# A change to a kernel

A Trainium2 kernel in Tile. Each change is traced through the code before it is run; then its result is given, and at the end why.

## The inputs

From the reference program:

~~~python
D_MODEL = 1024
BATCH = 1
SEQ = 256
DEPTH = 2
CHUNK = 64
Q_BLOCK = 128
ROPE_THETA = 10000.0
RMS_EPS = 1e-6
D_FF = 2816
DA_HEADS = 4
DA_HEAD_DIM = 64
DA_V_DIM = 2 * DA_HEAD_DIM
DA_WIDTH = DA_HEADS * DA_V_DIM
ML_HEADS = 4
ML_QK_DIM = 64
ML_V_DIM = 128
ML_WIDTH = ML_HEADS * ML_V_DIM
ML_CONV = 4
ML_QK_COLS = 2 * ML_HEADS * ML_QK_DIM
MIX_WIDTH = DA_WIDTH + ML_WIDTH
COLS = (DA_HEADS * 2 * DA_HEAD_DIM, DA_HEADS * 2 * DA_HEAD_DIM, DA_WIDTH,
        ML_QK_COLS, ML_WIDTH, ML_WIDTH, 2 * ML_HEADS)
SPLIT_IDX = tuple(int(s) for s in np.cumsum(COLS)[:-1])
IN_COLS = int(sum(COLS))
kernel_name = 'hybrid_diffattn_mlstm_macaron'
_drawn_inputs = setup_inputs
def setup_inputs(seed: int = 0) -> dict:
    key = jax.random.key(seed)
    ks = jax.random.split(key, 13)
    f32 = jnp.float32
    x = jax.random.normal(ks[0], (BATCH, SEQ, D_MODEL), f32)
    ffn_w_in = jax.random.normal(ks[1], (DEPTH, 2, D_MODEL, 2 * D_FF), f32) * D_MODEL ** -0.5
    ffn_w_out = jax.random.normal(ks[2], (DEPTH, 2, D_FF, D_MODEL), f32) * D_FF ** -0.5
    norm_gains = 1.0 + 0.05 * jax.random.normal(ks[3], (DEPTH, 6, D_MODEL), f32)
    mix_w_in = jax.random.normal(ks[4], (DEPTH, D_MODEL, IN_COLS), f32) * D_MODEL ** -0.5
    mix_w_out = jax.random.normal(ks[5], (DEPTH, MIX_WIDTH, D_MODEL), f32) * MIX_WIDTH ** -0.5
    da_lambda = 0.1 * jax.random.normal(ks[6], (DEPTH, 4, DA_HEAD_DIM), f32)
    da_subln_g = 1.0 + 0.05 * jax.random.normal(ks[7], (DEPTH, DA_V_DIM), f32)
    ml_conv_w = jax.random.normal(ks[8], (DEPTH, ML_CONV, ML_QK_COLS), f32) * ML_CONV ** -0.5
    ml_conv_b = 0.01 * jax.random.normal(ks[9], (DEPTH, ML_QK_COLS), f32)
    ml_gate_b = jnp.concatenate([
        0.1 * jax.random.normal(ks[10], (DEPTH, ML_HEADS), f32),
        jax.random.uniform(ks[11], (DEPTH, ML_HEADS), f32, minval=3.0, maxval=6.0)], axis=-1)
    ml_norm_g = 1.0 + 0.05 * jax.random.normal(ks[12], (DEPTH, ML_V_DIM), f32)
    return {'x': x, 'ffn_w_in': ffn_w_in, 'ffn_w_out': ffn_w_out, 'norm_gains': norm_gains,
            'mix_w_in': mix_w_in, 'mix_w_out': mix_w_out, 'da_lambda': da_lambda,
            'da_subln_g': da_subln_g, 'ml_conv_w': ml_conv_w, 'ml_conv_b': ml_conv_b,
            'ml_gate_b': ml_gate_b, 'ml_norm_g': ml_norm_g}
def setup_inputs(seed=0):
    import zlib
    import numpy as np
    out = dict(_drawn_inputs(seed))
    spreads = {}
    factors = {'ml_conv_b': 7.249}
    for name, (base, spread) in spreads.items():
        noise = np.random.default_rng([zlib.crc32(name.encode()), seed]).standard_normal(out[name].shape)
        drawn = base * np.exp(spread * noise) if base else spread * noise
        out[name] = __import__('jax').numpy.asarray(drawn.astype(out[name].dtype))
    for name, factor in factors.items():
        out[name] = (out[name] * factor).astype(out[name].dtype)
    return out
~~~

## The kernel

This version passes the check below. Parts that the changes do not touch are left out, as marked.

~~~python
import contextlib
import math
import numpy as np
import concourse.bass as bass
from concourse import mybir
F32 = mybir.dt.float32
F32R = mybir.dt.float32r
AF = mybir.ActivationFunctionType
ALU = mybir.AluOpType
AX = mybir.AxisListType
PSUM = bass.MemoryType.PSUM
P = 128
D = 1024
S = 256
NT = S // P
L = 2
DFF = 2816
NC_FF = DFF // 256
KT = D // P
CH = P
EPS = 1e-6
BIG = -1.0e30
DEFER = 3
TURN = 2
AHEAD = 2
AT = (0, 2, 6, 6, 7, 22, 24, 24, 24, 24, 36, 40, 24, 46, 34, 50, 43, 52, 52, 57, 61, 60, 61, 67, 67, 69, 71, 78, 74, 74, 78, 84)
FIRST = """W6 V3 T000 T001 A000 A001 B000 B001 W1 V1 T002 T003 H00 L00 A002 A003 B002 B003 W1 V1 M000 H01 L01
    T100 T101 T102 T103 M001 H02 L02 A100 A101 B100 B101 A102 A103 B102 B103 M002 H03 L03
    T010 T011 T012 T013 M100 A010 A011 B010 B011 A012 A013 B012 B013 T110 T111 T112 T113 M101 M102 M003 M103
    H10 L10 A110 A111 B110 B111 H11 L11 A112 A113 B112 B113 M010 M110 M011 M111 H12 L12 M012 M112 H13 L13 M013 M113"""
SCRATCH = 1024
FILL = 896
CFILL = 384
PIECES_FFN = 3 * NC_FF
MIX_GROUPS = (1536, 0, 512, 2048, 1024, 2560)
PIECES_MIX = 2 * len(MIX_GROUPS) + 4
PIECES_LAYER = 2 * PIECES_FFN + PIECES_MIX
C1 = (("wg", (L, KT, 8)), ("rope", (2, NT, 64)), ("convw", (L, 4, 4)), ("convb", (L, 4)),
      ("gda", (L,)), ("gml", (L,)), ("gateb", (L, 8)))
def _lam_init(l):
    return 0.8 - 0.6 * math.exp(-0.3 * l)
def _pack(inp):
# ... lines 43 to 48 left out
    def ffn(at, l, f):
        a = w_in[l, f].reshape(2, 4, P, 2, NC_FF, 256)
        a = a.transpose(4, 0, 2, 1, 3, 5).reshape(NC_FF, 2, P, 2048)
        b = w_out[l, f].reshape(NC_FF, 2, P, D).transpose(0, 2, 1, 3).reshape(NC_FF, P, 2048)
        order = [a[0, 0], a[0, 1]]
        for c in range(1, NC_FF):
            order += [a[c, 0], a[c, 1], b[c - 1]]
        for piece in order + [b[NC_FF - 1]]:
            w[at] = piece
            at += 1
    for l in range(L):
        at = l * PIECES_LAYER
        ffn(at, l, 0)
        at += PIECES_FFN
        for n, lo in enumerate(MIX_GROUPS):
            a = m_in[l][:, lo:lo + 512].reshape(2, 4, P, 512).transpose(0, 2, 1, 3)
            w[at + 2 * n:at + 2 * n + 2] = a.reshape(2, P, 2048)
        at += 2 * len(MIX_GROUPS)
        w[at:at + 4] = m_out[l].reshape(4, 2, P, D).transpose(0, 2, 1, 3).reshape(4, P, 2048)
        ffn(at + 4, l, 1)
# ... lines 69 to 79 left out
    inv = (f32(10000.0) ** (-np.arange(0, 64, 2, dtype=f32) / f32(64))).astype(f32)
    ang = np.arange(S, dtype=f32)[:, None] * inv[None, :]
    cos, sin = np.cos(ang).astype(f32), np.sin(ang).astype(f32)
    rope = np.stack([np.concatenate([cos, cos], 1), np.concatenate([-sin, sin], 1)])
    s = np.arange(P)[:, None]
    j = np.arange(P)[None, :]
    mask = np.where((s // CH == j // CH) & (s <= j), 0.0, BIG).astype(f32)
    first = (np.arange(S) % CH == 0)
    scan = np.stack([np.where(first, 0.0, 1.0), np.where(first, BIG, 0.0)]).astype(f32)
    def everywhere(v):
        return np.broadcast_to(np.asarray(v).reshape(1, -1), (P, np.asarray(v).size))
# ... lines 91 to 99 left out
    arrays["c1"] = np.concatenate([parts[n].reshape(P, -1) for n, _ in C1], 1)
    arrays["mask"] = mask
    arrays["scan"] = np.ascontiguousarray(np.broadcast_to(scan.reshape(1, 512), (100, 512)))
    return arrays
class _Trunk:
    def __init__(self, tc, a, out, pools):
        self.tc, self.nc, self.a, self.out = tc, tc.nc, a, out
        self.const, self.wr, self.wl, self.wh, self.tr, self.k2, self.k4, self.ded, self.hp, self.sm, self.ps = pools
        self.piece_at = 0
        self.n = 0
        self.turns = []
        self.halves = 0
        self.both = [None, None]
        self.lend = True
    def name(self, s):
        self.n += 1
        return f"{s}_{self.n}"
    TAGS = {"kwn": ("kwn", 1), "aT0": ("aT0", 1), "aT1": ("aT1", 1)}
    for _n in ("nat", "ra", "rb", "rv", "tmp", "y", "so", "xg"):
        TAGS[_n] = ("ev", 5)
    def t2(self, nm, shape=(P, 512), dt=F32):
        tag, bufs = self.TAGS.get(nm, ("k2", 4))
        return self.k2.tile(list(shape), dt, tag=tag, bufs=bufs, name=self.name(nm))
    def t4(self, nm, shape):
        return self.k4.tile(list(shape), F32, tag="k4", name=self.name(nm))
    def small(self, nm, shape, bufs=None):
        return self.sm.tile(list(shape), F32, tag=nm, name=self.name(nm))
    def junk_tile(self, n=512):
        return self.k2.tile([P, n], mybir.dt.bfloat16, tag="junk", bufs=2, name=self.name("junk"))
    def bank(self, tag, shape=(P, 512)):
        return self.ps.tile(list(shape), F32, tag=tag, name=self.name(tag))
    def bank_pin(self, shape=(P, 512)):
        return self.ps.tile(list(shape), F32, tag="pin", bufs=2, name=self.name("pin"))
    def bank_tr(self, shape=(P, 512)):
        return self.ps.tile(list(shape), F32, tag="ptr", bufs=2, name=self.name("ptr"))
    def bank_bk(self, shape=(P, 512)):
        return self.ps.tile(list(shape), F32, tag="bk", bufs=4, name=self.name("bk"))
    def constants(self):
        t = self.const.tile([P, P + L * 3 * KT], F32, name="c_0")
        self.nc.scalar.dma_start(t, self.a["c0"])
        self.ident, self.gpre = t[:, 0:P], t[:, P:]
    def constants_mix(self):
        nc, a = self.nc, self.a
        c1 = self.const.tile([P, sum(math.prod(v) for _, v in C1)], F32, name="c_1")
        self.after(nc.sync.dma_start(c1, a["c1"]), [self.load])
        at = 0
        for name, shape in C1:
            n = math.prod(shape)
            dims = " ".join("abc"[:len(shape)])
            v = c1[:, at:at + n].rearrange(f"p ({dims}) -> p {dims}", **dict(zip("abc", shape)))
            setattr(self, name, v)
            at += n
        self.scan = self.const.tile([100, 2, S], F32, name="c_scan")
        self.after(nc.sync.dma_start(self.scan.rearrange("p a b -> p (a b)"), a["scan"]), [self.load])
        for l in range(L):
            nc.gpsimd.tensor_scalar(self.gda[:, l:l + 1], self.gda[:, l:l + 1], 1.0 - _lam_init(l), None, op0=ALU.mult)
        nc.gpsimd.tensor_scalar(self.gml, self.gml, 0.5, None, op0=ALU.mult)
        self.wgc = self.const.tile([P, L, KT, 16], F32R, name="c_wgc")
        ia = nc.scalar.activation(self.wgc[:, :, :, 0:8], self.wg, AF.Copy)
        iv = nc.vector.tensor_tensor(self.wgc[:, :, :, 8:16], self.wg, self.wgc[:, :, :, 0:8].bitcast(F32), op=ALU.subtract)
        mraw = self.t2("mraw", (P, P))
        self.after(nc.sync.dma_start(mraw, a["mask"]), [self.load])
        self.mask = self.const.tile([P, P], F32R, name="c_mask")
        self.identr = self.const.tile([P, P], F32R, name="c_identr")
        nc.scalar.activation(self.mask, mraw, AF.Copy)
        self.after(nc.scalar.activation(self.identr, self.ident, AF.Copy), [ia])
        lamv = self.t2("lamv", (P, L, 4, 64))
        self.after(nc.sync.dma_start(lamv.rearrange("p l a b -> p l (a b)"), a["lam"].partition_broadcast(P)), [self.load])
        prod = self.t2("lamp", (P, L, 2, 64))
        nc.vector.tensor_tensor(prod, lamv[:, :, 0::2, :], lamv[:, :, 1::2, :], op=ALU.mult)
        sums = self.const.tile([P, L, 2], F32, name="c_lams")
        nc.vector.tensor_reduce(sums, prod, axis=AX.X, op=ALU.add)
        self.lamsum = sums
        self.neglam = self.const.tile([P, L], F32, name="c_neglam")
        self.g2 = self.ded.tile([P, NT, 2, 4, 32], F32, name="g2")
        nc.gpsimd.memset(self.g2, 0.0)
        self.hot = self.const.tile([100, 4], F32, name="c_hot")
        ih = nc.vector.tensor_reduce(self.hot, self.ident[0:100].rearrange("p (a b) -> p b a", a=4)[:, 0:4, :], axis=AX.X,
                                     op=ALU.add)
        self.after(ih, [iv])
        self.ul = self.ded.tile([100, S], F32R, name="ul")
# ... lines 181 to 183 left out
        self.md = self.ded.tile([100, NT, 4, P], F32R, name="md")
        nc.gpsimd.memset(self.md.bitcast(F32), 0.0)
        for t in range(NT):
            i = nc.scalar.activation(self.md[0:36, t], self.hot[0:36].unsqueeze(2).broadcast_to([36, 4, P]), AF.Copy)
            self.after(i, [ia])
        self.hotp = self.const.tile([P, 2, P], F32R, name="c_hotp")
# ... lines 190 to 192 left out
        self.qk = self.ded.tile([P, 4, S], F32, name="qk")
        self.qd = self.ded.tile([P, 2, CH], F32, name="qd")
        self.vx = self.ded.tile([P, NT, 4, P + 1], F32, name="vx")
        self.wt = self.ded.tile([P, NT, 2, 2, P], F32, name="wt")
        nc.gpsimd.memset(self.vx, 1.0)
        self.xpad = self.ded.tile([P, 4, S + 3], F32, name="xpad")
        nc.gpsimd.memset(self.xpad[:, :, 0:3], 0.0)
        self.ex = self.ded.tile([P, 2, CH], F32, name="ex")
        self.eh = self.ded.tile([P, CH], F32R, name="eh")
        for v in (self.ex, self.eh.bitcast(F32)):
            nc.gpsimd.memset(v, 0.0)
        self.gT = self.ded.tile([P, NT, P], F32, name="gT")
        nc.gpsimd.memset(self.gT, 0.0)
    def after(self, ins, others):
        for o in others:
            self.tc.add_manual_dep(ins.ins, o.ins.name, mybir.DependencyInfo(
                mybir.DependencyClass.NoSync, mybir.DependencyReason.DATA), reason="turn")
    def table(self, name, last=None):
        self.loaded = self.nc.scalar.preload_act_table_set(name)
        self.after(self.loaded, self.users + ([last] if last else []))
        self.users = []
    def func(self, *args, **kw):
        i = self.nc.scalar.activation(*args, **kw)
        self.after(i, [self.loaded])
        self.users.append(i)
        return i
    def piece(self):
        parts = self.begin_piece()
        return [parts(), parts()]
# ... lines 222 to 227 left out
        def part():
            j = next(js)
            lo, hi = self.half_tiles(i, j)
            ia = nc.scalar.activation(hi, raw[:, j], AF.Copy)
            iv = nc.vector.tensor_tensor(lo, raw[:, j], hi.bitcast(F32), op=ALU.subtract)
            for oa, ov in self.turns.pop(0) if self.turns else ():
                self.after(ia, [oa] if oa else [])
                self.after(iv, [ov] if ov else [])
            return hi, lo
        return part
    def half_tiles(self, i, j):
        pools = (self.k4, "k4", self.k4, "k4") if self.lend and self.halves % 10 in (2, 5, 8) else (self.wl, "wl", self.wh, "wh")
        self.halves += 1
        return [pools[n].tile([P, 1024], F32R, tag=pools[n + 1], name=f"{nm}_{i}_{j}") for n, nm in ((0, "wl"), (2, "wh"))]
    def raw_tile(self, i):
        return self.wr.tile([P, 2, 1024], F32, tag="wr", name=f"wr_{i}")
    def start(self):
        nc, a = self.nc, self.a
        sp, act = nc.sync, nc.scalar
        def load_x(q, t, hf, c=slice(0, 512)):
            q.dma_start(self.x[t][:, hf * 512 + c.start:hf * 512 + c.stop], a["x"][t, hf][:, c])
        def load_w(q, i, k, n=1):
            if k == 0:
                self.early[i] = self.raw_tile(i)
            q.dma_start(self.early[i].rearrange("p a b -> p (a b)")[:, k * 512:(k + n) * 512].rearrange("p (k c) -> p k c", k=n),
                        a["w"][i].rearrange("a b -> (a b)").rearrange("(k p c) -> p k c", k=4, p=P)[:, k:k + n])
# ... lines 254 to 264 left out
        load_w(sp, 1, 2, 2)
    def first_chunk(self, pins, xT):
        nc = self.nc
        ptr, th, tl, hi, lo = {}, {}, {}, {}, {}
        def T(t, hf, k):
            if k % 2 == 0:
                bank = (self.bank_pin if hf else self.bank_bk)((P, 4, P)) if k else self.bank_tr((P, 4, P))
                for j in range(k, k + 2):
                    ptr[t, hf, j] = bank[:, j, :]
            if k == 0:
                th[t, hf], tl[t, hf] = self.operand(hf, t, t == 0)
                xT[t].append((th[t, hf], tl[t, hf]))
            at = (4 * hf + k) * P
            nc.tensor.transpose(ptr[t, hf, k], self.x[t][:, at:at + P], self.ident)
        def gain(hf, k):
            return self.gpre[:, 4 * hf + k:4 * hf + k + 1]
        def A(t, hf, k):
            nc.scalar.activation(th[t, hf][:, k], ptr[t, hf, k], AF.Copy, scale=gain(hf, k))
        def B(t, hf, k):
            nc.vector.scalar_tensor_tensor(tl[t, hf][:, k], ptr[t, hf, k], gain(hf, k), th[t, hf][:, k].bitcast(F32),
                                           op0=ALU.mult, op1=ALU.subtract)
        def raw(i, k):
            return self.early[i].rearrange("p a b -> p (a b)")[:, k * 512:(k + 1) * 512]
        def H(i, k):
            if k % 2 == 0:
                lo[i, k // 2], hi[i, k // 2] = self.half_tiles(i, k // 2)
            self.cast = nc.scalar.activation(self.cols({k // 2: (hi[i, k // 2], lo[i, k // 2])}, k)[0], raw(i, k), AF.Copy)
        def L(i, k):
            wh, wl = self.cols({k // 2: (hi[i, k // 2], lo[i, k // 2])}, k)
            self.split = nc.vector.tensor_tensor(wl, raw(i, k), wh.bitcast(F32), op=ALU.subtract)
        def M(t, i, k):
            wh, wl = self.cols({k // 2: (hi[i, k // 2], lo[i, k // 2])}, k)
            xh, xl = th[t, i][:, k], tl[t, i][:, k]
            start, stop = (i, k) == (0, 0), (i, k) == (1, 3)
            nc.tensor.matmul(pins[t], xh, wh, start=start, stop=False)
            nc.tensor.matmul(pins[t], xl, wh, start=False, stop=False)
            nc.tensor.matmul(pins[t], xh, wl, start=False, stop=stop)
        ops = dict(T=T, A=A, B=B, H=H, L=L, M=M, W=self.warm, V=lambda n: self.warm(n, P))
        for step in FIRST.split():
            ops[step[0]](*(int(c) for c in step[1:]))
    def warm(self, n, cols=512):
        bank = self.bank_bk()
        one = self.nc.const_aps.tensor(1.0, (P, 1), mybir.dt.bfloat16)
        for _ in range(n):
            self.nc.tensor.matmul(bank[:, 0:cols], one.broadcast_to([P, P]), one.broadcast_to([P, cols]), start=True, stop=True)
    @staticmethod
    def cols(piece, k):
        c = slice((k % 2) * 512, (k % 2) * 512 + 512)
        hi, lo = piece[k // 2]
        return hi[:, c], lo[:, c]
    def mm3(self, ps, xh, xl, wh, wl, start, stop):
        mm = self.nc.tensor.matmul
        mm(ps, xh, wh, start=start, stop=False)
        mm(ps, xh, wl, start=False, stop=False)
        mm(ps, xl, wh, start=False, stop=stop)
    def operand(self, part, t, new):
        if new:
            self.both[part] = self.tr.tile([P, 4, 2 * NT, P], F32R, tag="both", name=self.name("both"))
        return self.both[part][:, :, t, :], self.both[part][:, :, NT + t, :]
    def rsqrt(self, ss, width=1):
        r = self.small(f"rs{width}", (P, width))
        self.nc.gpsimd.tensor_tensor(r, ss, self.half[:, :width], op=ALU.pow)
        return r
    def prenorm(self, t, gi):
        return [self.prenorm_half(t, gi, hf) for hf in range(2)]
    def prenorm_half(self, t, gi, hf):
        nc, x = self.nc, self.x[t]
        ptr = self.bank_tr((P, 4, P))
        for k in range(4):
            nc.tensor.transpose(ptr[:, k, :], x[:, (4 * hf + k) * P:(4 * hf + k + 1) * P], self.ident)
        xg = self.t2("xg", (P, 4, P))
        th, tl = self.operand(hf, t, t == 0)
        gcol = self.gpre[:, gi * KT + 4 * hf:gi * KT + 4 * hf + 4]
        nc.vector.tensor_tensor(xg, ptr, gcol.unsqueeze(2).broadcast_to([P, 4, P]), op=ALU.mult)
        ia = nc.scalar.activation(th, xg, AF.Copy)
        iv = nc.vector.tensor_tensor(tl, xg, th.bitcast(F32), op=ALU.subtract)
        self.last = (ia, iv)
        return th, tl
    def square(self, t, hf, ss):
        return self.nc.scalar.activation(self.junk_tile(), self.x[t][:, hf * 512:hf * 512 + 512], AF.Square,
                                         scale=1.0 / 32, accum_out=ss[:, hf:hf + 1])
    def rstd(self, t):
        ss = self.small("ss", (P, 2))
        for hf in range(2):
            self.square(t, hf, ss)
        return self.rsqrt_sum(ss, EPS)
    def rsqrt_sum(self, ss, eps):
        s1 = self.small("s1", (P, 1))
        self.nc.vector.scalar_tensor_tensor(s1, ss[:, 0:1], eps, ss[:, 1:2], op0=ALU.add, op1=ALU.add)
        return self.rsqrt(s1)
    def load_gpost(self, gi):
        g = self.const.tile([P, D], F32, tag="gpost", bufs=1, name=self.name("gpost"))
        self.after(self.nc.sync.dma_start(g, self.a["gpost"][gi].partition_broadcast(P)), [self.load])
        return g
    def postnorm(self, t, po, g, half, store=False):
        nc, x = self.nc, self.x[t]
        ss = self.small("ssp", (P, 2))
        tmp = [self.t2("tmp") for _ in range(2)]
        def square(hf):
            return nc.scalar.activation(self.junk_tile(), po[hf], AF.Square, scale=1.0 / (16 if half else 32),
                                        accum_out=ss[:, hf:hf + 1])
        def scaled(hf):
            nc.vector.tensor_tensor(tmp[hf], po[hf], g[:, hf * 512:hf * 512 + 512], op=ALU.mult)
        square(0)
        scaled(0)
        ia = square(1)
        r = self.rsqrt_sum(ss, EPS * (4 if half else 1))
        scaled(1)
        for lo, n in ((0, 512), (512, 256), (768, 256)) if store else ((0, 512), (512, 512)):
            c, k = slice(lo, lo + n), slice(lo % 512, lo % 512 + n)
            iv = nc.vector.scalar_tensor_tensor(x[:, c], tmp[lo // 512][:, k], r, x[:, c], op0=ALU.mult, op1=ALU.add)
            if store:
                (nc.scalar if lo == 512 else nc.sync).dma_start(self.out[t][:, c], x[:, c])
        return ia, iv
    def run(self, phases):
        xT, r, last = [], [], []
        def enter(t, ph):
            xT.append(self.prenorm(t, ph))
            last.append(self.last)
        region = contextlib.ExitStack()
        post = []
        for ph in range(phases):
            half = ph % 3 != 1
            now = (xT, r)
            seen = 0
            self.turns = [[], [], [], [], last[:1], post] if ph else []
            for step in (self.ffn if half else self.mixer)(now, ph):
                if step == "second":
                    enter(1, ph)
                    r.append(self.rstd(1))
                    self.turns = [last[1:]] * 6
                elif step == "running":
                    region.close()
                elif step == "middle":
                    if ph == 0:
                        self.constants_mix()
                elif step == "ending":
                    region.enter_context(self.tc.manual_schedule(engines={mybir.EngineType.PE}))
                elif step == "next":
                    if ph + 1 < phases:
                        xT, r, last = [], [], []
                        enter(0, ph + 1)
                else:
                    post = [self.postnorm(seen, step[1], step[2], half, ph + 1 == phases)]
                    seen += 1
                    if seen == NT and ph + 1 < phases:
                        r.append(self.rstd(0))
        region.close()
    def ffn_hidden(self, pin, r):
        nc = self.nc
        sil = self.t2("sil", (P, 256))
        self.func(sil, pin[:, 0:256], AF.Silu, scale=r)
        h = self.t2("h", (P, 256))
        nc.vector.scalar_tensor_tensor(h, pin[:, 256:512], r, sil, op0=ALU.mult, op1=ALU.mult)
        return h
    def ffn_split(self, h):
        nc = self.nc
        ptr = self.bank_tr((P, 2, P))
        for k in range(2):
            nc.tensor.transpose(ptr[:, k, :], h[:, k * P:(k + 1) * P], self.ident)
        hh, hl = self.ffn_operand()
        self.ffn_hilo(ptr, hh, hl)
        return [(hh[:, k, :], hl[:, k, :]) for k in range(2)]
    def ffn_operand(self):
        return [self.hp.tile([P, 2, P], F32R, tag=n, name=self.name(n)) for n in ("hh", "hl")]
    def ffn_hilo(self, h, hh, hl):
        self.nc.scalar.activation(hh, h, AF.Copy)
        self.nc.vector.tensor_tensor(hl, h, hh.bitcast(F32), op=ALU.subtract)
    def ffn_evac(self, pin, r):
        return self.ffn_split(self.ffn_hidden(pin, r))
    def token_scales(self, r):
        nc = self.nc
        ptr = self.bank_tr((P, NT * P))
        for t in range(NT):
            nc.tensor.transpose(ptr[:, t * P:(t + 1) * P], r[t].broadcast_to([P, P]), self.ident)
        rows = self.const.tile([P, NT * P], F32, tag="rows", bufs=1, name=self.name("rows"))
        nc.scalar.activation(rows, ptr, AF.Copy)
        return rows
    def ffn_block(self, bank, rows):
        nc, n = self.nc, NT * P
        su = self.t2("su", (P, 2, n))
        for i in range(2):
            nc.scalar.activation(su[:, i], bank[i][:, n:2 * n], AF.Copy)
            nc.vector.tensor_tensor(su[:, i], bank[i][:, 0:n], su[:, i], op=ALU.add)
            nc.vector.tensor_tensor(su[:, i], su[:, i], rows, op=ALU.mult)
            if i == 0:
                self.func(su[:, 0], su[:, 0], AF.Silu)
        nc.vector.tensor_tensor(su[:, 1], su[:, 1], su[:, 0], op=ALU.mult)
        return su[:, 1].rearrange("p (t j) -> p t j", t=NT)
    def ffn_turned(self, banks, rows, late):
        ops = [self.ffn_operand() for _ in range(2)]
        for j in range(2):
            h = self.ffn_block(banks[j], rows)
            if late:
                for t in range(NT):
                    self.ffn_hilo(h[:, t], *(v[:, j] for v in ops[t]))
            else:
                self.ffn_hilo(h, *ops[j])
        return [[tuple(v[:, j] for v in ops[t]) if late else tuple(v[:, t] for v in ops[j]) for j in range(2)] for t in range(NT)]
    def ffn(self, pre, gi_post):
        xT, r = pre
        def in_piece(t, kh, pin, w):
            xh, xl = xT[t][kh]
            for k in range(4):
                self.mm3(pin, xh[:, k, :], xl[:, k, :], *self.cols(w, k),
                         start=kh == 0 and k == 0, stop=kh == 1 and k == 3)
        def out_part(c, t, h, wo):
            for hf in range(2):
                for k in range(2):
                    self.mm3(po[t][hf], *h[t][k], *self.cols(wo, 2 * k + hf),
                             start=c == 0 and k == 0, stop=c == NC_FF - 1 and k == 1)
        def in_turned(banks, w, both, last):
            blocks = [(banks[j][i], slice(i * 256 + j * P, i * 256 + j * P + P)) for j in range(2) for i in range(2)]
            for group, khs in ((blocks, (0,)), (blocks[:2], (1,)), (blocks[2:], (1,))) if last else ((blocks, (0, 1)),):
                for kh in khs:
                    for b, c in group:
                        for k in range(4):
                            self.nc.tensor.matmul(b, self.cols(w[kh], k)[0][:, c], both[kh][:, k].rearrange("p i t -> p (i t)"),
                                                  start=kh == 0 and k == 0, stop=False, skip_group_check=True)
                for b, c in group:
                    for kh in khs:
                        for k in range(4):
                            self.nc.tensor.matmul(b[:, 0:NT * P], self.cols(w[kh], k)[1][:, c], both[kh][:, k, 0:NT].rearrange("p i t -> p (i t)"),
                                                  start=False, stop=kh == 1 and k == 3, skip_group_check=True)
        po, pend = None, []
        if not xT:
            xT += [[], []]
            pins = [self.bank_bk() for _ in range(NT)]
            self.piece_at = 2
            with self.tc.manual_schedule(engines={mybir.EngineType.PE, mybir.EngineType.Activation, mybir.EngineType.DVE}):
                self.first_chunk(pins, xT)
            self.turns = [[(self.cast, self.split)]]
            for t in range(NT):
                ss = self.small("ss", (P, 2))
                for hf in range(2):
                    self.after(self.square(t, hf, ss), [self.cast])
                r.append(self.rsqrt_sum(ss, EPS))
            h = [self.ffn_evac(pins[t], r[t]) for t in range(NT)]
            begin = 1
        else:
            w0 = [self.piece(), self.piece()]
            w1 = [self.piece()]
            pa, pa1 = self.bank_pin(), self.bank_pin()
            in_piece(0, 0, pa, w0[0])
            in_piece(0, 1, pa, w0[1])
            ha = self.ffn_hidden(pa, r[0])
            yield "second"
            in_piece(0, 0, pa1, w1[0])
            ha = self.ffn_split(ha)
            pb = self.bank_pin()
            in_piece(1, 0, pb, w0[0])
            in_piece(1, 1, pb, w0[1])
            yield "running"
            w1.append(self.piece())
            in_piece(0, 1, pa1, w1[1])
            hb = self.ffn_evac(pb, r[1])
            pend = [(0, [ha, hb], self.piece())]
            pb1 = self.bank_pin()
            ha1 = self.ffn_evac(pa1, r[0])
            in_piece(1, 0, pb1, w1[0])
            in_piece(1, 1, pb1, w1[1])
            po = [[self.bank_bk() for _ in range(2)] for _ in range(NT)]
            for t in range(NT):
                out_part(0, t, *pend[0][1:])
            pend = []
            h = [ha1, self.ffn_evac(pb1, r[1])]
            begin = 2
        for c in range(begin, NC_FF):
            ws = [self.piece(), self.piece()]
            pend.append((c - 1, h, self.piece()))
            if c == 3:
                g = self.load_gpost(gi_post)
                yield "middle"
            if c < TURN:
                pins = [self.bank_pin() for _ in range(NT)]
                for kh in range(2):
                    for t in range(NT):
                        in_piece(t, kh, pins[t], ws[kh])
                h = [self.ffn_evac(pins[t], r[t]) for t in range(NT)]
            else:
                if c == TURN:
                    rows, both = self.token_scales(r), list(self.both)
                banks = [[self.bank_pin() for _ in range(2)], [self.bank_tr() for _ in range(2)]]
                in_turned(banks, ws, both, c == NC_FF - 1)
                if c == NC_FF - 1:
                    break
                h = self.ffn_turned(banks, rows, c > NC_FF - DEFER - 1)
            if len(pend) == DEFER - 1 or po is None:
                if po is None:
                    po = [[self.bank_bk() for _ in range(2)] for _ in range(NT)]
                cc, hc, wo = pend.pop(0)
                for t in range(NT):
                    out_part(cc, t, hc, wo)
        yield "ending"
        pend.append((c, self.ffn_turned(banks, rows, True), self.piece()))
        for p in pend:
            out_part(p[0], 0, *p[1:])
        yield "done", po[0], g
        for p in pend[:-1]:
            out_part(p[0], 1, *p[1:])
        yield "next"
        out_part(pend[-1][0], 1, *pend[-1][1:])
        yield "done", po[1], g
    def mixer(self, pre, gi_post):
        m = _Mixer(self, pre, gi_post // 3)
        ws = [self.piece(), self.piece()]
        self.lend = False
        ws1 = [self.piece()]
        pins, pins1 = [self.bank_pin()], [self.bank_pin()]
        m.part(0, 0, pins[0], ws[0])
        m.part(0, 1, pins[0], ws[1])
        m.gate_part(0)
        m.conv_input(0, pins[0])
        yield "second"
        m.part(0, 0, pins1[0], ws1[0])
        m.conv_input_t(0)
        pins.append(self.bank_pin())
        ws1.append(self.piece())
        m.gate_part(1)
        gpost = []
        m.traverse(self, pins[1], ws, pins1, ws1, lambda: gpost.append(self.load_gpost(gi_post)))
        gpost = gpost[0]
        self.lend = True
        ws = [self.piece() for _ in range(4)]
        po = [[self.bank_bk() for _ in range(2)] for _ in range(NT)]
        def outp(t, part, hf):
            for k in range(4):
                yh, yl = m.yT[t][part]
                self.mm3(po[t][hf], yh[:, k, :], yl[:, k, :], *self.cols(ws[2 * part + k // 2], 2 * (k % 2) + hf),
                         start=part == 0 and k == 0, stop=part == 1 and k == 3)
        outp(0, 0, 0)
# ... lines 596 to 599 left out
        outp(0, 1, 1)
        yield "done", po[0], gpost
        outp(1, 0, 0)
        outp(1, 0, 1)
        yield "next"
        outp(1, 1, 0)
        outp(1, 1, 1)
        yield "done", po[1], gpost
    def lambdas(self):
        nc = self.nc
        self.func(self.lamsum, self.lamsum, AF.Exp)
        for i in range(L):
            n = self.neglam[:, i:i + 1]
            nc.vector.tensor_tensor(n, self.lamsum[:, i, 1:2], self.lamsum[:, i, 0:1], op=ALU.subtract)
            nc.vector.tensor_scalar(n, n, -_lam_init(i), None, op0=ALU.add)
class _Mixer:
    def __init__(self, tr, pre, l):
        self.tr, self.l = tr, l
        self.xT, self.r = pre
        self.yT = [[None, None] for _ in range(NT)]
        self.conved = None
        self.rot, self.qkT, self.so, self.p = [], [], [], {}
        self.aT, self.lsum, self.hn, self.y = [None] * NT, [None] * NT, [None] * NT, [None] * NT
        nc = tr.nc
        self.T, self.mm, self.act = nc.tensor.transpose, nc.tensor.matmul, nc.scalar.activation
        self.stt, self.tt = nc.vector.scalar_tensor_tensor, nc.vector.tensor_tensor
        self.ts = nc.vector.tensor_scalar
    def traverse(self, tr, pin, ws, pins1, ws1, load_gpost):
        steps = [(lambda k=k: self.part_step(1, k // 4, k % 4, pin, ws[k // 4])) for k in range(8)]
        late = {8: [lambda: self.conv_input(1, pin)]}
        def group(evac, pieces, pins, order=((0, 0), (0, 1), (1, 0), (1, 1))):
            for kh, t in order:
                for k in range(4):
                    steps.append(lambda t=t, kh=kh, k=k: self.part_step(t, kh, k, pins(t), pieces[kh]))
                if kh == 1:
                    late.setdefault(len(steps), []).append(lambda t=t: evac(pins(t), t))
        def new_bank():
            banks = {}
            def get(t):
                if t not in banks:
                    banks[t] = tr.bank_pin()
                return banks[t]
            return get
        b1 = {0: pins1[0]}
        def pin1(t):
            if t not in b1:
                b1[t] = tr.bank_pin()
            return b1[t]
        group(self.rope, ws1, pin1, order=((1, 0), (0, 1), (1, 1)))
# ... lines 649 to 655 left out
                    def cast(kh=kh, j=j, pieces=pieces, begin=begin):
                        if not begin:
                            begin.append(tr.begin_piece())
                        pieces[kh][j] = begin[0]()
# ... lines 660 to 662 left out
        for at, stage in self.stages():
# ... lines 664 to 672 left out
    def stages(self):
# ... lines 674 to 706 left out
        ))
    def part(self, t, kh, pin, w):
        for k in range(4):
            self.part_step(t, kh, k, pin, w)
    def part_step(self, t, kh, k, pin, w):
        xh, xl = self.xT[t][kh]
        self.tr.mm3(pin, xh[:, k, :], xl[:, k, :], *self.tr.cols(w, k), start=kh == 0 and k == 0, stop=kh == 1 and k == 3)
    def transposed(self, a, tag="ptr"):
        ptr = self.tr.bank_tr((P, 4, P)) if tag == "ptr" else self.tr.bank_bk((P, 4, P))
        for b in range(4):
            self.T(ptr[:, b, :], a[:, b * P:(b + 1) * P], self.tr.ident)
        return ptr
    def hilo(self, ptr, gain, part, t):
        th, tl = self.tr.operand(part, t, t == 0)
        self.act(th, ptr, AF.Copy, scale=gain)
        self.stt(tl, ptr, gain, th.bitcast(F32), op0=ALU.mult, op1=ALU.subtract)
        return th, tl
    def conv_input(self, t, pin):
        tr = self.tr
        if t == 0:
            self.xpad = tr.xpad
        nat = tr.t2("nat")
        with tr.tc.high_priority():
            self.act(nat, pin, AF.Copy, scale=self.r[t])
        self.nat = nat
    def conv_input_t(self, t):
        self.act(self.xpad[:, :, 3 + t * P:3 + (t + 1) * P], self.transposed(self.nat), AF.Copy)
    def conv(self, blocks):
        tr, l = self.tr, self.l
        if self.conved is None:
            self.conved = tr.t4("conv", (P, 4, S))
        conv = self.conved
        for b in blocks:
            self.act(conv[:, b, :], self.xpad[:, b, 0:S], AF.Identity, scale=tr.convw[:, l, b, 0:1],
                     bias=tr.convb[:, l, b:b + 1])
            for j in range(1, 4):
                self.stt(conv[:, b, :], self.xpad[:, b, j:j + S], tr.convw[:, l, b, j:j + 1], conv[:, b, :],
                         op0=ALU.mult, op1=ALU.add)
    def conv_silu(self):
        tr, conv = self.tr, self.conved
        tr.func(tr.qk, conv, AF.Silu)
        self.q, self.kT = tr.qk[:, 0:2, :], tr.qk[:, 2:4, :]
        tr.table("exp_and_others", self.rv)
    def gate_part(self, t):
        tr, l, mm = self.tr, self.l, self.mm
        if t == 0:
            self.pgt = tr.bank_bk((16, NT, P))
        for kt in range(KT):
            xh, xl = (v[:, kt % 4, :] for v in self.xT[t][kt // 4])
            mm(self.pgt[:, t, :], tr.wgc[:, l, kt, :], xh, start=kt == 0, stop=False)
            mm(self.pgt[:, t, :], tr.wgc[:, l, kt, :], xl, start=False, stop=kt == KT - 1)
    def gate_copy(self):
        self.tr.table("natural_log_exp_and_others", self.act(self.tr.gT[0:16], self.pgt, AF.Copy))
# ... lines 760 to 771 left out
    def gate_logs(self):
        tr, gn = self.tr, self.gn
        lg = self.lg = tr.small("lg", (P, NT, 4))
        self.stt(lg, gn[:, :, 4:8], -1.0, gn[:, :, 4:8], op0=ALU.mult, op1=ALU.min)
        tr.func(lg, lg, AF.Exp)
        tr.func(lg, lg, AF.Ln, bias=1.0)
        if self.l == 0:
            tr.lambdas()
    def gate_log_f(self):
        for t in range(NT):
            self.stt(self.tr.g2[:, t, 1, :, 0:4], self.gn[:, t, 4:8].unsqueeze(1).broadcast_to([P, 4, 4]), 0.0,
                     self.lg[:, t].unsqueeze(1).broadcast_to([P, 4, 4]), op0=ALU.min, op1=ALU.subtract)
    def gate_rows(self):
        tr, T, g2 = self.tr, self.T, self.tr.g2
        ptg = self.ptg = tr.bank_bk((100, 2, S))
        for i in (1, 0):
            for t in range(NT):
                T(ptg[:, i, t * P:(t + 1) * P], g2[:, t, i].rearrange("p a b -> p (a b)")[:, 0:100], tr.ident)
# ... lines 790 to 811 left out
    def gate_exps(self, t):
        tr = self.tr
        cols = slice(t * P, t * P + P)
        pe = tr.bank_bk()
        self.mm(pe, tr.ul[:, cols], tr.md[:, t].rearrange("p h j -> p (h j)"), start=True, stop=False)
        self.mm(pe, tr.identr, tr.mask.unsqueeze(1).broadcast_to([P, 4, P]), start=False, stop=True)
        eE = tr.t2("eE")
        tr.func(eE, pe, AF.Exp)
        self.eE.append(eE)
# ... lines 821 to 847 left out
    def intra_weights(self):
# ... lines 849 to 856 left out
        for t in range(NT):
            for hh in range(2):
                eE = self.eE[t].rearrange("p (a b j) -> p a b j", a=2, b=2)
                self.stt(tr.wt[:, t, :, hh, :], pss[hh][:, t], 0.125, eE[:, :, hh, :], op0=ALU.mult, op1=ALU.mult)
    def rope(self, pin, t):
        tr, tt = self.tr, self.tt
        v, a, b = tr.t2("rv"), tr.t2("ra"), tr.t2("rb")
# ... lines 864 to 874 left out
    def roped(self, i, t, scale):
        if t == 0:
            self.qkT.append(self.tr.t4("qkT", (P, 4, S)))
        self.act(self.qkT[i][:, :, t * P:(t + 1) * P], self.transposed(self.rot[2 * i + t]), AF.Copy, scale=scale)
    def values_da(self, pin, t):
        if t == 0:
            self.vd = self.tr.t4("vd", (P, NT, 512))
        with self.tr.tc.high_priority():
            i = self.act(self.vd[:, t, :], pin, AF.Copy, scale=self.r[t])
        if t == 0:
            self.tr.table("silu_and_others", i)
# ... lines 886 to 920 left out
        ptr = tr.bank_tr((P, t + 1, nh, P))
# ... lines 922 to 927 left out
    def attend(self, t):
        tr, l = self.tr, self.l
        po = tr.bank_bk((P, 4, P))
# ... lines 931 to 940 left out
        sc = tr.rsqrt(ss, 4)
        y = tr.t2("y", (P, 4, P))
        self.tt(y, po, sc.unsqueeze(2).broadcast_to([P, 4, P]), op=ALU.mult)
        self.y[t] = y
    def attended(self, t):
        y = self.transposed(self.y[t].rearrange("p h e -> p (h e)"))
        self.yT[t][0] = self.hilo(y, self.tr.gda[:, self.l:self.l + 1], 0, t)
    def values_ml(self, pin, t):
        with self.tr.tc.high_priority():
            self.act(self.tr.vx[:, t, :, 0:P], pin.rearrange("p (h e) -> p h e", h=4),
                                            AF.Copy, scale=self.r[t])
    def state(self):
        tr = self.tr
        pd = tr.bank_bk((P, 2, P + 1))
        for pr in range(2):
            for hh in range(2):
                self.mm(pd[hh * 64:hh * 64 + 64, pr, :], self.kwn[:, 2 * pr + hh, :], tr.vx[:, 0, 2 * pr + hh, :],
                        start=True, stop=True)
        self.C = tr.small("C", (P, 2, P + 1))
        tr.nc.vector.tensor_copy(self.C, pd)
    def numerators(self, t):
        tr, mm = self.tr, self.mm
        num = [tr.bank_bk((P, 2, P + 1)) for _ in range(2)]
        for pr in range(2):
            for hh in range(2):
                mm(num[hh][:, pr, :], tr.wt[:, t, pr, hh, :], tr.vx[:, t, 2 * pr + hh, :],
                   start=pr == 0, stop=t == 0, skip_group_check=True)
        if t:
            for pr in range(2):
                for hh in range(2):
                    rows = slice(hh * 64, hh * 64 + 64)
                    mm(num[hh][:, pr, :], tr.qd[rows, pr, :], self.C[rows, pr, :], start=False, stop=True,
                       skip_group_check=True)
        return num
    def output_gate(self, pin, t):
        tr = self.tr
        rh = tr.small("rhalf", (P, 1))
        self.ts(rh, self.r[t], 0.5, None, op0=ALU.mult)
        so = tr.t2("so", (P, 4, P))
        with tr.tc.high_priority():
            tr.func(so.rearrange("p h e -> p (h e)"), pin, AF.Tanh, scale=rh)
        self.stt(so, so, 1.0, self.hn[t], op0=ALU.add, op1=ALU.mult)
        self.so.append(so)
    def normed_ml(self, t):
        tr, act, tt = self.tr, self.act, self.tt
# ... lines 986 to 988 left out
        for h in range(4):
            act(tr.junk_tile(P), num[h % 2][:, h // 2, 0:P], AF.Square, scale=2.0 ** -3.5, accum_out=ss[:, h:h + 1])
        for hh in range(2):
            act(dm[:, hh::2], num[hh][:, :, P], AF.Abs)
        tt(dm, dm, self.wem[:, 1 + t, :], op=ALU.max)
        tt(dm, dm, dm, op=ALU.mult)
        self.stt(ss, dm, EPS, ss, op0=ALU.mult, op1=ALU.add)
        self.ts(ss, ss, 1e-37, 1e37, op0=ALU.max, op1=ALU.min)
        sc = tr.rsqrt(ss, 4)
        y = tr.t2("hn", (P, 4, P))
        for hh in range(2):
            tt(y[:, hh::2, :], num[hh][:, :, 0:P], sc[:, hh::2].unsqueeze(2).broadcast_to([P, 2, P]), op=ALU.mult)
        self.hn[t] = y
    def outputs_ml(self, t):
        y = self.transposed(self.so[t].rearrange("p h e -> p (h e)"))
        self.yT[t][1] = self.hilo(y, self.tr.gml[:, self.l:self.l + 1], 1, t)
def _trunk(tc, a, out, phases=3 * L):
    nc = tc.nc
    with contextlib.ExitStack() as st:
        def pool(name, bufs, **kw):
            return st.enter_context(tc.tile_pool(name=name, bufs=bufs, **kw))
        fill = pool("fill", 1)
        fill.tile([P, FILL // 4], F32, name="fill")
        wr, wl, wh, trp, k4 = pool("wr", 3), pool("wl", 7), pool("wh", 7), pool("tr", 4), pool("k4", 6)
        hp, k2, const, ded = pool("hp", 4), pool("k2", 10), pool("const", 1), pool("ded", 1)
        const.tile([P, CFILL // 4], F32, name="cfill")
        pools = (const, wr, wl, wh, trp, k2, k4, ded, hp, pool("sm", 2), pool("ps", 1, space=PSUM))
        tr = _Trunk(tc, a, out, pools)
        tr.x = [tr.const.tile([P, D], F32, name=f"x{t}") for t in range(NT)]
        tr.early = {}
        tr.start()
        tr.users = []
        tr.table("silu_and_others")
        tr.half = tr.const.tile([P, 16], F32, name="c_half")
        nc.gpsimd.memset(tr.half, -0.5)
        tr.run(phases)
def kernel(**inputs):
    import concourse.bacc as bacc
    import concourse.tile as tile
    from concourse.bass_utils import run_bass_kernel_spmd
    nc = bacc.Bacc("TRN2", target_bir_lowering=False, num_devices=1, dynamic_dma_scratch_size=SCRATCH)
    arrays, aps = {}, {}
    for name, v in _pack(inputs).items():
        arrays[f"in_{name}_dram"] = v
        aps[name] = nc.dram_tensor(f"in_{name}_dram", v.shape, mybir.dt.from_np(v.dtype), kind="ExternalInput").ap()
    out = nc.dram_tensor("out_0_dram", (NT, P, D), F32, kind="ExternalOutput").ap()
    with tile.TileContext(nc, schedule_with_timeline_sim=True) as tc:
        _trunk(tc, aps, out)
    res = run_bass_kernel_spmd(nc, [arrays], core_ids=[0])
    return res.results[0]["out_0_dram"].reshape(1, S, D)
~~~

## The check

Each version is built for the chip and then run in the instruction-level simulator with its race detector on. The run must end, and the outputs must be finite and agree with the reference within bounds. A version can fail by a data race, a semaphore race, a deadlock, NaN or inf, wrong values, a read of memory that it has not written, or a refusal by the build. The simulator fills memory that was never written with NaN and refuses most reads of bytes that still belong to an earlier tile. Tile gives a tile its slot at its first write; tiles of one tag take their slots in the order in which the code first writes them, while other ready work may be reordered; a deadlock over slots is found when the kernel is built.

## Change 1, to the kernel above

~~~diff
--- before.py
+++ after.py
@@ -5,6 +5,7 @@
 from concourse import mybir
 F32 = mybir.dt.float32
 F32R = mybir.dt.float32r
+U16 = mybir.dt.uint16
 AF = mybir.ActivationFunctionType
 ALU = mybir.AluOpType
 AX = mybir.AxisListType
@@ -21,7 +22,7 @@
 EPS = 1e-6
 BIG = -1.0e30
 DEFER = 3
-TURN = 2
+TURN = 10
 AHEAD = 2
 AT = (0, 2, 6, 6, 7, 22, 24, 24, 24, 24, 36, 40, 24, 46, 34, 50, 43, 52, 52, 57, 61, 60, 61, 67, 67, 69, 71, 78, 74, 74, 78, 84)
 FIRST = """W6 V3 T000 T001 A000 A001 B000 B001 W1 V1 T002 T003 H00 L00 A002 A003 B002 B003 W1 V1 M000 H01 L01
@@ -115,7 +116,7 @@
         self.n += 1
         return f"{s}_{self.n}"
     TAGS = {"kwn": ("kwn", 1), "aT0": ("aT0", 1), "aT1": ("aT1", 1)}
-    for _n in ("nat", "ra", "rb", "rv", "tmp", "y", "so", "xg"):
+    for _n in ("nat", "ra", "rb", "rv", "tmp", "y", "so", "xg", "h", "planes", "turned", "hT"):
         TAGS[_n] = ("ev", 5)
     def t2(self, nm, shape=(P, 512), dt=F32):
         tag, bufs = self.TAGS.get(nm, ("k2", 4))
@@ -410,28 +411,27 @@
                     if seen == NT and ph + 1 < phases:
                         r.append(self.rstd(0))
         region.close()
-    def ffn_hidden(self, pin, r):
-        nc = self.nc
+    def ffn_hidden(self, pin, r, h):
         sil = self.t2("sil", (P, 256))
         self.func(sil, pin[:, 0:256], AF.Silu, scale=r)
-        h = self.t2("h", (P, 256))
-        nc.vector.scalar_tensor_tensor(h, pin[:, 256:512], r, sil, op0=ALU.mult, op1=ALU.mult)
-        return h
-    def ffn_split(self, h):
+        self.nc.vector.scalar_tensor_tensor(h, pin[:, 256:512], r, sil, op0=ALU.mult, op1=ALU.mult)
+    def ffn_planes(self, h):
         nc = self.nc
-        ptr = self.bank_tr((P, 2, P))
-        for k in range(2):
-            nc.tensor.transpose(ptr[:, k, :], h[:, k * P:(k + 1) * P], self.ident)
+        planes = self.t2("planes", (P, 2, 512), U16)
+        nc.scalar.activation(planes, h.rearrange("p t j -> p (t j)").bitcast(U16).rearrange("p (n u) -> p u n", u=2), AF.Copy)
+        turned = self.t2("turned", (P, 8, P), U16)
+        nc.sync.dma_start_transpose(turned, planes.rearrange("p u n -> p (u n)"))
+        hT = self.t2("hT", (P, 4, P))
+        nc.vector.tensor_copy(hT.rearrange("p b n -> p (b n)").bitcast(U16).rearrange("p (n u) -> p u n", u=2),
+                              turned.rearrange("p (u b) n -> p u (b n)", u=2))
         hh, hl = self.ffn_operand()
-        self.ffn_hilo(ptr, hh, hl)
-        return [(hh[:, k, :], hl[:, k, :]) for k in range(2)]
+        self.ffn_hilo(hT, hh.rearrange("p t k n -> p (t k) n"), hl.rearrange("p t k n -> p (t k) n"))
+        return [[(hh[:, t, k], hl[:, t, k]) for k in range(2)] for t in range(NT)]
     def ffn_operand(self):
-        return [self.hp.tile([P, 2, P], F32R, tag=n, name=self.name(n)) for n in ("hh", "hl")]
+        return [self.hp.tile([P, 2, 2, P], F32R, tag=n, name=self.name(n)) for n in ("hh", "hl")]
     def ffn_hilo(self, h, hh, hl):
         self.nc.scalar.activation(hh, h, AF.Copy)
         self.nc.vector.tensor_tensor(hl, h, hh.bitcast(F32), op=ALU.subtract)
-    def ffn_evac(self, pin, r):
-        return self.ffn_split(self.ffn_hidden(pin, r))
     def token_scales(self, r):
         nc = self.nc
         ptr = self.bank_tr((P, NT * P))
@@ -451,16 +451,13 @@
                 self.func(su[:, 0], su[:, 0], AF.Silu)
         nc.vector.tensor_tensor(su[:, 1], su[:, 1], su[:, 0], op=ALU.mult)
         return su[:, 1].rearrange("p (t j) -> p t j", t=NT)
-    def ffn_turned(self, banks, rows, late):
-        ops = [self.ffn_operand() for _ in range(2)]
+    def ffn_turned(self, banks, rows):
+        ops = self.ffn_operand()
         for j in range(2):
             h = self.ffn_block(banks[j], rows)
-            if late:
-                for t in range(NT):
-                    self.ffn_hilo(h[:, t], *(v[:, j] for v in ops[t]))
-            else:
-                self.ffn_hilo(h, *ops[j])
-        return [[tuple(v[:, j] for v in ops[t]) if late else tuple(v[:, t] for v in ops[j]) for j in range(2)] for t in range(NT)]
+            for t in range(NT):
+                self.ffn_hilo(h[:, t], *(v[:, t, j] for v in ops))
+        return [[tuple(v[:, t, j] for v in ops) for j in range(2)] for t in range(NT)]
     def ffn(self, pre, gi_post):
         xT, r = pre
         def in_piece(t, kh, pin, w):
@@ -473,9 +470,9 @@
                 for k in range(2):
                     self.mm3(po[t][hf], *h[t][k], *self.cols(wo, 2 * k + hf),
                              start=c == 0 and k == 0, stop=c == NC_FF - 1 and k == 1)
-        def in_turned(banks, w, both, last):
+        def in_turned(banks, w, both):
             blocks = [(banks[j][i], slice(i * 256 + j * P, i * 256 + j * P + P)) for j in range(2) for i in range(2)]
-            for group, khs in ((blocks, (0,)), (blocks[:2], (1,)), (blocks[2:], (1,))) if last else ((blocks, (0, 1)),):
+            for group, khs in ((blocks, (0,)), (blocks[:2], (1,)), (blocks[2:], (1,))):
                 for kh in khs:
                     for b, c in group:
                         for k in range(4):
@@ -499,7 +496,10 @@
                 for hf in range(2):
                     self.after(self.square(t, hf, ss), [self.cast])
                 r.append(self.rsqrt_sum(ss, EPS))
-            h = [self.ffn_evac(pins[t], r[t]) for t in range(NT)]
+            h = self.t2("h", (P, NT, 256))
+            for t in range(NT):
+                self.ffn_hidden(pins[t], r[t], h[:, t])
+            h = self.ffn_planes(h)
             begin = 1
         else:
             w0 = [self.piece(), self.piece()]
@@ -507,27 +507,25 @@
             pa, pa1 = self.bank_pin(), self.bank_pin()
             in_piece(0, 0, pa, w0[0])
             in_piece(0, 1, pa, w0[1])
-            ha = self.ffn_hidden(pa, r[0])
+            h = self.t2("h", (P, NT, 256))
+            self.ffn_hidden(pa, r[0], h[:, 0])
             yield "second"
             in_piece(0, 0, pa1, w1[0])
-            ha = self.ffn_split(ha)
             pb = self.bank_pin()
             in_piece(1, 0, pb, w0[0])
             in_piece(1, 1, pb, w0[1])
             yield "running"
             w1.append(self.piece())
             in_piece(0, 1, pa1, w1[1])
-            hb = self.ffn_evac(pb, r[1])
-            pend = [(0, [ha, hb], self.piece())]
+            self.ffn_hidden(pb, r[1], h[:, 1])
+            pend = [(0, self.ffn_planes(h), self.piece())]
             pb1 = self.bank_pin()
-            ha1 = self.ffn_evac(pa1, r[0])
+            h = self.t2("h", (P, NT, 256))
+            self.ffn_hidden(pa1, r[0], h[:, 0])
             in_piece(1, 0, pb1, w1[0])
             in_piece(1, 1, pb1, w1[1])
-            po = [[self.bank_bk() for _ in range(2)] for _ in range(NT)]
-            for t in range(NT):
-                out_part(0, t, *pend[0][1:])
-            pend = []
-            h = [ha1, self.ffn_evac(pb1, r[1])]
+            self.ffn_hidden(pb1, r[1], h[:, 1])
+            h = self.ffn_planes(h)
             begin = 2
         for c in range(begin, NC_FF):
             ws = [self.piece(), self.piece()]
@@ -536,27 +534,27 @@
                 g = self.load_gpost(gi_post)
                 yield "middle"
             if c < TURN:
-                pins = [self.bank_pin() for _ in range(NT)]
+                pins = [self.bank_pin() if c % 2 else self.bank_tr() for _ in range(NT)]
                 for kh in range(2):
                     for t in range(NT):
                         in_piece(t, kh, pins[t], ws[kh])
-                h = [self.ffn_evac(pins[t], r[t]) for t in range(NT)]
+                h = self.t2("h", (P, NT, 256))
+                for t in range(NT):
+                    self.ffn_hidden(pins[t], r[t], h[:, t])
+                h = self.ffn_planes(h)
             else:
-                if c == TURN:
-                    rows, both = self.token_scales(r), list(self.both)
+                rows, both = self.token_scales(r), list(self.both)
                 banks = [[self.bank_pin() for _ in range(2)], [self.bank_tr() for _ in range(2)]]
-                in_turned(banks, ws, both, c == NC_FF - 1)
-                if c == NC_FF - 1:
-                    break
-                h = self.ffn_turned(banks, rows, c > NC_FF - DEFER - 1)
-            if len(pend) == DEFER - 1 or po is None:
+                in_turned(banks, ws, both)
+                break
+            if len(pend) == DEFER - 1:
                 if po is None:
                     po = [[self.bank_bk() for _ in range(2)] for _ in range(NT)]
                 cc, hc, wo = pend.pop(0)
                 for t in range(NT):
                     out_part(cc, t, hc, wo)
         yield "ending"
-        pend.append((c, self.ffn_turned(banks, rows, True), self.piece()))
+        pend.append((c, self.ffn_turned(banks, rows), self.piece()))
         for p in pend:
             out_part(p[0], 0, *p[1:])
         yield "done", po[0], g
@@ -1010,7 +1008,7 @@
         fill = pool("fill", 1)
         fill.tile([P, FILL // 4], F32, name="fill")
         wr, wl, wh, trp, k4 = pool("wr", 3), pool("wl", 7), pool("wh", 7), pool("tr", 4), pool("k4", 6)
-        hp, k2, const, ded = pool("hp", 4), pool("k2", 10), pool("const", 1), pool("ded", 1)
+        hp, k2, const, ded = pool("hp", 2), pool("k2", 10), pool("const", 1), pool("ded", 1)
         const.tile([P, CFILL // 4], F32, name="cfill")
         pools = (const, wr, wl, wh, trp, k2, k4, ded, hp, pool("sm", 2), pool("ps", 1, space=PSUM))
         tr = _Trunk(tc, a, out, pools)
~~~

### Trace

1. Hunks, in order.
 - `U16` is added.
 - `TURN` goes from 2 to 10.
 - Tag "ev" (5 slots) gains h, planes, turned, hT.
 - `ffn_hidden` writes into a passed `h` slice. `ffn_split` and `ffn_evac` give way to `ffn_planes`: a ScalarE copy, an SP DMA transpose, a VectorE copy, then hi/lo.
 - `ffn_operand` tiles go from [P,2,P] to [P,2,2,P].
 - `ffn_turned` loses `late`; `in_turned` loses `last`.
 - The first chunks of `ffn` use a joint `h`; the early `po`, `out_part(0, ...)` and `pend = []` go.
 - In the loop, even chunks below TURN use the "ptr" banks, the turned form runs once before `break`, and the pop test loses `or po is None`.
 - Pool "hp" goes from 4 to 2.

2. `planes` layout. `h` is [P,2,256] F32, 512 words. Viewed as U16 it is 1024 halves; `"p (n u) -> p u n"` puts all low halves in plane 0 and all high halves in plane 1. Source and output are both [P,2,512]. ScalarE computes in fp32, and integers below 65536 are exact there. Both operands are SBUF tiles, so no PSUM write rule applies. Could a half-word read as a NaN? No: the dtype is an integer one.

3. Transpose layout. The source is [128,1024] and the destination [P,8,P], so block b should hold source columns 128b..128b+127 turned. Blocks 0–3 are the low halves and 4–7 the high ones. `"p (u b) n -> p u (b n)"` and the interleaving destination of `hT` put low back beside high. Block b = 2t+k matches `"p t k n -> p (t k) n"`. The Trainium skill's DMA page asks for HWDGE, an SBUF destination, a 2-byte dtype, partitions in multiples of 16 and 32-byte alignment. SP, a 2 KiB tile, 128 partitions and U16 fit these, although it names bf16 and fp16 as its 2-byte examples. The same page warns that transposes on two streams corrupt each other; every printed one is on `nc.sync`, a single stream. The values come out right.

4. "ev" slots. h, planes, turned and hT are each 2048 bytes, as `xg` and `tmp` are, so the slot size does not grow. Else branch order: h0, two xg from "second", planes, turned, hT, h1. hT, the sixth, and h1 take slots of earlier tiles: h0's last reader is the `planes` copy, earlier in the code, and the xg tiles are read by the hi/lo before it. No reader of a displaced tile stands after the tile displacing it.

5. Banks. For c = 2, `pins` are two "ptr" banks; c = 3 takes two "pin" banks; at c = 10 `token_scales` takes a "ptr" bank, then `banks` takes two of each. The readers of the older ones precede. `po` takes four "bk" banks at c = 2. In phase 0 `first_chunk` uses "bk" banks for `pins` and for transposes, all read by then. This holds.

6. Weight pieces. Else branch: a0 twice, a1 twice, b0; then per c two a and b(c-1). That matches `order` in `_pack`. The inner part of `begin_piece` is left out.

7. `pend` by hand, else branch. Start: [0], with h for chunk 1. c = 2: [0,1], h for 2 is made, length 2 equals `DEFER - 1`, `po` is made and 0 popped. c = 3: [1,2], pop 1. Middle, c = 6: [4,5], pop 4. c = 9: [7,8], h for 9, pop 7. c = 10: [8,9], then `break`. In phase 0, c = 1 leaves [0] without a pop, and the sequence is the same from c = 2. The `start=c == 0` matmul is still the first into each bank.

8. "hp" slots in the loop. `hh` and `hl` each have 2 slots of 2 KiB, one whole chunk per tile. At c = 6 the tiles of 4 and 5 are live when chunk 6's `ffn_hilo` wants a slot. Chunk 4's readers, `out_part(4, t, ...)`, stand later in the code. Is that a cycle? They depend on chunk 4's operands, weights and `po`, none of which needs chunk 6, and no PE region is open there after "running". The matmuls may be taken ahead, so slot 4 comes free. No cycle arises here.

9. "hp" slots at the tail. After the break the two slots per tag hold chunks 8 and 9. `yield "ending"` runs `region.enter_context(self.tc.manual_schedule(engines={mybir.EngineType.PE}))`, which by its name and arguments puts PE in the order written. Then `self.ffn_turned(banks, rows)` calls `self.ffn_operand()` and wants a third tile for chunk 10. The order on PE that follows is:
 - `out_part(p[0], 0, *p[1:])` for 8, 9, 10;
 - after "done", `out_part(p[0], 1, *p[1:])` for 8, 9;
 - after "next" (the next prenorm), `out_part` of 10 for t = 1.

 Chunk 8's tile is read as `hh[:, 0, k]` by the first group and as `hh[:, 1, k]` by the second, so it is freed only after out_part(8, 1).

10. Closing the circle. out_part(10, 0) on PE needs chunk 10's `hh`; its first write in `ffn_hilo` needs a slot; the oldest slot, chunk 8's, needs out_part(8, 1); that stands behind out_part(10, 0) on PE. Chunk 9's slot needs out_part(9, 1), also behind. Could another tile free a slot? No, "hh" has just these two.

11. Does the former code show the same count? There four tiles per tag were held, and for c = 8, 9, 10 the `late` form made one tile per token: 8t0, 8t1, 9t0, 9t1. Chunk 10 needed two, and out_part(8, 0) and out_part(9, 0), ahead of out_part(10, 0), freed 8t0 and 9t0. The new tile joins both tokens, which removes exactly that release.

12. Remaining places. `in_turned` always takes the former last-chunk grouping, and `both` is read after both tokens' operands are written. `ffn_hilo(h[:, t], ...)` has matching [P,P] shapes. No further fault shows.

13. Weighing. The layout through the transpose holds; its legality for U16 is the smaller doubt. The wait in steps 9 and 10 arises in phase 0 and needs no particular timing, provided the manual region keeps PE in written order. The forecast is a deadlock over the "hh"/"hl" slots at the end of the first FFN, found when the kernel is built.

Verdict before the run: it deadlocks (chance of passing: 9 in 100).

### Result

The version deadlocked.

~~~text
DeadlockException: Deadlock detected!
Tile hh_141_1529 (needed by I-1540, InstActivation from kernel.py::433) is waiting for a slot of tag 'hh' of pool 'hp' (bufs=2); all of that tag's slots are held by hh_123_1275, hh_133_1396.
Tile wr_38_2029 (needed by I-2030, InstDMACopy from kernel.py::227) is waiting for a slot of tag 'wr' of pool 'wr' (bufs=3); all of that tag's slots are held by wr_35_1718, wr_36_1819, wr_37_1938.
If the tiles on a line above must be live at the same time, raise bufs= for their tag or give some of them another tag.
  line 1033, in kernel: with tile.TileContext(nc, schedule_with_timeline_sim=True) as tc:
~~~

## Trying a fix

Steps 9 and 10 found it: `hh_141` is chunk 10's tile, and `hh_123` and `hh_133` are those of chunks 8 and 9, filling `bufs=2`. The `wr_38` line likely follows from the stopped PE. A repair can be release per token; a third 2 KiB slot per tag would cost space.

~~~diff
--- before.py
+++ after.py
@@ -425,9 +425,10 @@
         nc.vector.tensor_copy(hT.rearrange("p b n -> p (b n)").bitcast(U16).rearrange("p (n u) -> p u n", u=2),
                               turned.rearrange("p (u b) n -> p u (b n)", u=2))
-        hh, hl = self.ffn_operand()
-        self.ffn_hilo(hT, hh.rearrange("p t k n -> p (t k) n"), hl.rearrange("p t k n -> p (t k) n"))
-        return [[(hh[:, t, k], hl[:, t, k]) for k in range(2)] for t in range(NT)]
+        ops = [self.ffn_operand() for _ in range(NT)]
+        for t in range(NT):
+            self.ffn_hilo(hT[:, 2 * t:2 * t + 2], *ops[t])
+        return [[tuple(v[:, k] for v in ops[t]) for k in range(2)] for t in range(NT)]
     def ffn_operand(self):
-        return [self.hp.tile([P, 2, 2, P], F32R, tag=n, name=self.name(n)) for n in ("hh", "hl")]
+        return [self.hp.tile([P, 2, P], F32R, tag=n, name=self.name(n)) for n in ("hh", "hl")]
     def ffn_hilo(self, h, hh, hl):
         self.nc.scalar.activation(hh, h, AF.Copy)
@@ -453,10 +454,10 @@
         return su[:, 1].rearrange("p (t j) -> p t j", t=NT)
     def ffn_turned(self, banks, rows):
-        ops = self.ffn_operand()
+        ops = [self.ffn_operand() for _ in range(NT)]
         for j in range(2):
             h = self.ffn_block(banks[j], rows)
             for t in range(NT):
-                self.ffn_hilo(h[:, t], *(v[:, t, j] for v in ops))
-        return [[tuple(v[:, t, j] for v in ops) for j in range(2)] for t in range(NT)]
+                self.ffn_hilo(h[:, t], *(v[:, j] for v in ops[t]))
+        return [[tuple(v[:, j] for v in ops[t]) for j in range(2)] for t in range(NT)]
     def ffn(self, pre, gi_post):
         xT, r = pre
@@ -1009,5 +1010,5 @@
         fill.tile([P, FILL // 4], F32, name="fill")
         wr, wl, wh, trp, k4 = pool("wr", 3), pool("wl", 7), pool("wh", 7), pool("tr", 4), pool("k4", 6)
-        hp, k2, const, ded = pool("hp", 2), pool("k2", 10), pool("const", 1), pool("ded", 1)
+        hp, k2, const, ded = pool("hp", 4), pool("k2", 10), pool("const", 1), pool("ded", 1)
         const.tile([P, CFILL // 4], F32, name="cfill")
         pools = (const, wr, wl, wh, trp, k2, k4, ded, hp, pool("sm", 2), pool("ps", 1, space=PSUM))
~~~

With one tile per token, `out_part(8, 0)` and `out_part(9, 0)` free two slots per tag before `out_part(10, 0)` needs chunk 10. Four slots of 1 KiB for each of two tags take 8 KiB, as the two of 2 KiB did, so no space is added. The transpose, the planes and the joint `h` stay. What remains open is what the deadlock hid: the U16 transpose has not yet run, and the "ev" and weight slots in later phases have not been scheduled. Chance of passing: 77 in 100.

The patched version passed the check.

The run confirms that per-token tiles with four slots per tag end the deadlock and that the planes, the U16 transpose and the later phases give right values in the simulator; the patched version was not run on a chip. It cures the fault and adds no ordering edge. It gives up the change's joint operand tile, and the single hi/lo pair in `ffn_planes` becomes two. No other place needs mending, and no hunk was tested alone. Release per token need not be the only repair: by the count in steps 9 and 10, a third 2 KiB slot per tag would also hold chunk 10's tile, if 4 KiB more over the two tags fit beside the other pools; that was not run.

## Why change 1 failed

A tile gives up its slot only after its last access, here its last reader. In an engine stream kept in written order, a matmul must not wait for a slot that only a later matmul there frees. Here the order comes from the PE `manual_schedule` region opened at "ending", and the slot count from `hp`. Before the change, the `late` form gave each token its own tile, so the token 0 matmuls of the two pending chunks freed enough slots for the last one.

On a chip. The build stops while the instructions are being ordered, so no program exists and nothing reaches a chip.

The trace in hindsight. Steps 9 and 10 decide it, and they hold. Step 11 gives what protected the original, and the patched version restores that. Step 9 took the effect of `manual_schedule` "by its name and arguments", a reading that the message bears out. Step 8's clearance of the earlier chunks agrees with the stop at the last chunk of the first FFN. Step 3's doubt about U16 in the transpose, weighed in step 13, is settled for the build and simulator only, since the patched version keeps those lines. Step 6 leaves the inner part of `begin_piece` open.

To carry over. When tiles are merged or their pool's slot count is cut, list each tile's last reader in the manually ordered engine's stream, and check that enough slots come free before the first matmul that needs the next tile.
